# A change to a kernel

A Trainium2 kernel in raw Bass. Each change is traced through the code before it is run; then its result is given, and at the end why.

## The inputs

From the reference program:

~~~python
D_MODEL = 2048
BATCH = 1
SEQ = 256
DEPTH = 1
DEC_BATCH = 8
DEC_SEQ = 4
PAST_LEN = 2048
PAGE_SIZE = 128
LRU_WIDTH = D_MODEL // 2
POOL_WIDTH = D_MODEL - LRU_WIDTH
MIX_WIDTH = LRU_WIDTH + POOL_WIDTH
LRU_HEADS = 8
LRU_HEAD_DIM = LRU_WIDTH // LRU_HEADS
CONV_WIDTH = 4
LRU_C = 8.0
POOL_WINDOWS = (2, 4, 8, 16)
POOL_GROUPS = len(POOL_WINDOWS)
POOL_GROUP_DIM = POOL_WIDTH // POOL_GROUPS
POOL_HIST = max(POOL_WINDOWS) - 1
PEER_HEADS = 8
PEER_NKEYS = 128
PEER_EXPERTS = PEER_NKEYS * PEER_NKEYS
PEER_TOPK = 16
PEER_DKEY = 256
PEER_DHALF = PEER_DKEY // 2
PEER_BLOCK = 128
N_MOD = 6
EPS = 1e-6
kernel_name = 'hymba_rglru_pool_peer_adaln_step'
~~~

The reference program's inputs, by name, type and shape:

~~~text
x_prompt: float32 [1, 256, 2048]
x_sample: float32 [8, 4, 2048]
c_prompt: float32 [1, 2048]
c_sample: float32 [8, 2048]
state_conv: float32 [1, 8, 3, 1024]
state_lru: float32 [1, 8, 1024]
state_pool: float32 [1, 8, 15, 1024]
w_ada: float32 [1, 2048, 12288]
b_ada: float32 [1, 12288]
norm1_g: float32 [1, 2048]
w_in: float32 [1, 2048, 3072]
conv_w: float32 [1, 4, 1024]
conv_b: float32 [1, 1024]
lru_wa: float32 [1, 8, 128, 128]
lru_ba: float32 [1, 8, 128]
lru_wx: float32 [1, 8, 128, 128]
lru_bx: float32 [1, 8, 128]
lru_lambda: float32 [1, 1024]
pool_w: float32 [1, 4, 256, 256]
pool_b: float32 [1, 4, 256]
pool_scale: float32 [1, 1024]
gnorm_lru_g: float32 [1, 1024]
gnorm_pool_g: float32 [1, 1024]
w_out: float32 [1, 2048, 2048]
norm2_g: float32 [1, 2048]
peer_wq: float32 [1, 2048, 2048]
peer_keys: float32 [1, 8, 2, 128, 128]
peer_u: float32 [1, 16384, 2048]
peer_v: float32 [1, 16384, 2048]
final_g: float32 [2048]
~~~

## The kernel

This version passes the check below. Parts that the changes do not touch are left out, as marked.

~~~python
import numpy as np
import concourse.bass as bass
from concourse import mybir
from contextlib import ExitStack, contextmanager
F = mybir.dt.float32
FR = mybir.dt.float32r
BF = mybir.dt.bfloat16
I32 = mybir.dt.int32
U32 = mybir.dt.uint32
ALU = mybir.AluOpType
ACT = mybir.ActivationFunctionType
AX = mybir.AxisListType
P = 128
D = 2048
DC = D // P
SEQ = 256
NB, NS = 8, 4
TD = SEQ
# ... lines 19 to 25 left out
HEADS, TOPK = 8, 16
# ... lines 27 to 33 left out
PL = PAT + NB * PS
PAIRS = [(a, TOPK // (a + 1)) for a in range(8)]
NCAND = sum(n for _, n in PAIRS) + 8
TT = 3
RAW, SPL = 4, 2
NZ = 24
# ... lines 40 to 42 left out
FRONT = [("ada", 1, k) for k in range(DC)] + [("blk", 0, b, k) for b in range(4) for k in range(4)]
# ... lines 44 to 60 left out
_z, _out, _q = ([FRONT.index((k, n)) for n in range(m)] for k, m in (("z", NZ), ("o", DC), ("q", DC)))
SPECIAL = (_z[0], _z[1], _q[0], _q[1])
ZP = NZ + 2 * DC
EG = 8
NG = P // EG
# ... lines 66 to 76 stand in the diff
POOL_AT = [_z[10], _z[10], _z[10] + 1, _z[11] - 1, _z[11], _z[11], _z[11] + 1, _z[12]]
LRUW_AT = POOL_AT[7] + 1
CONV_AT = [_z[12], _z[12] + 1, _z[13], _z[13] + 1, _z[14] + 1, _z[15], _z[16], _z[16] + 1]
LRU_AT = [max(LRUW_AT + 3 + c, CONV_AT[c] + 2) for c in range(8)]
# ... lines 81 to 90 left out
def place(u):
    return NSPLIT + u - M0 if u >= M0 else sum(1 for v in SPLIT_UNITS if v < u)
# ... lines 93 to 98 left out
def rank(u):
    return u - sum(1 for v in SPECIAL if v < u) - sum(1 for v in AUX if v < u)
# ... lines 101 to 105 left out
def issue_at(u):
    if u in _z[2:]:
        return _z[_z.index(u) - 2] - 0.5
    return {_out[0]: _z[22] - 0.5, _out[1]: _z[23] - 0.5}.get(u, u)
ISSUES = sorted((u for u in range(NU) if u not in SPECIAL), key=issue_at)
# ... lines 111 to 144 left out
def tile_shape(i):
    return (P, HEADS) if i < TT - 1 else (P, HEADS * NB * NS // P)
# ... lines 147 to 157 left out
class Chain:
    def __init__(self, eng, sem):
        self.eng, self.sem, self.n, self.base = eng, sem, 0, None
    def done(self, ins):
        ins.then_inc(self.sem, 1)
        self.n += 1
    def wait(self):
        self.eng.wait_ge(self.sem, self.n if self.base is None else self.base + (self.n - self.start))
    def link(self, ins):
        self.done(ins)
        self.wait()
    @contextmanager
    def loop(self, first, end, per):
        count = end - first
        with self.eng.Fori(first, end) as i:
            self.start = self.n
            self.base = i * per + (self.n - first * per)
            yield i
            assert self.n - self.start == per, (self.n - self.start, per)
        self.n = self.start + count * per
        self.base = None
def at_least(eng, sem, value):
    if not isinstance(value, int) or value > 0:
        eng.wait_ge(sem, value)
# ... lines 182 to 185 left out
def hybrid_step(nc, w_stream, vecs_d, c_d, hist_d, x_d, lruw_d, poolw_d, keys_d,
                o_y, o_conv, o_lru, o_pool):
    ctx = ExitStack()
    with ctx:
        def sb(name, shape, dt=F, scope=None):
            return (scope or ctx).enter_context(nc.sbuf_tensor(name, shape, dt))
        def sem(name):
            return ctx.enter_context(nc.semaphore(name))
        raw = sb("raw", [P, RAW, 2048])
        w_hi = sb("w_hi", [P, SPL, 2048], FR)
        w_lo = sb("w_lo", [P, SPL, 2048], FR)
        act_hi = sb("act_hi", [P, DC, T], FR)
        act_lo = sb("act_lo", [P, DC, T], FR)
        x = sb("x", [P, DC, T])
        vecs = sb("vecs", [P, NV])
        mod = sb("mod", [P, 6, DC, NC])
        scale1 = sb("scale1", [P, DC, NC])
        scale2 = sb("scale2", [P, DC, NC])
        ones = sb("ones", [P, P])
        ident = sb("ident", [P, P])
        iota = sb("iota", [P, P])
        epsc = sb("epsc", [P, 1])
        rstd = sb("rstd", [P, 2, T])
        soft = sb("soft", [P, 6, LC])
        fix = sb("fix", [P, 2, HIST])
        o_cv = sb("o_cv", [P, LC, NC, CW - 1])
# ... lines 212 to 217 stand in the diff
        rows = sb("rows", [P, 2 * 2048 + 2 * TD])
        gw_pl = sb("gw_pl", [P, DC * T], FR)
        gw_lo = sb("gw_lo", [P, 2, EG, TD], FR)
        tail = sb("tail", [P, 2048 + 2 * 2048])
        gw_hi = gw_pl[:, 0:2 * EG * TD].rearrange("p (a e t) -> p a e t", e=EG, t=TD)
        prod = rows[:, 2 * 2048:].rearrange("p (a t) -> p a t", t=TD)
        picked = [rows[:, 0:2048], rows[:, 2048:2 * 2048]]
        gates0 = rows[:, 2048:2 * 2048].rearrange("p (k t) -> p k t", t=TD)
        y_out = rows[:, 0:DC * T].rearrange("p (c t) -> p c t", t=T)
        v_sum = tail[:, 0:2048]
        acc = tail[:, 2048:].rearrange("p (a d) -> p a d", d=D)
        gelq = tail[:, 0:DC * T].rearrange("p (k t) -> p k t", t=T)
# ... lines 230 to 239 stand in the diff
        def vec(name):
            o, w = VOFF[name]
            return vecs[:, o:o + w]
        at = [0]
        def carve(n):
            at[0] += n
            assert at[0] <= MIXN
# ... lines 247 to 250 left out
        assert ra_o == DC * T
# ... lines 252 to 275 left out
        own_raw = {_z[0]: view(ra_o, 2048), _z[1]: view(ra_o + 2048, 2048), _q[0]: view(wts_o, 2048), _q[1]: view(gate_o, 2048)}
        x_raw = x[:, :, :].rearrange("p c t -> p (c t)")
        def raw_of(u):
            if u in AUX:
                i = AUX.index(u) % XRAW
# ... lines 281 to 292 left out
        topf = view(carve(2 * HEADS * TOPK), HEADS, 2, TOPK)
        cand = view(carve(HEADS * NCAND), HEADS, NCAND)
        cidx = view(carve(HEADS * NCAND), HEADS, NCAND)
        cand2 = sc2[:, :, 0:NCAND]
        sel = view(carve(3 * P), 3, P)
        gsum = view(carve(HEADS), HEADS)
        best = view(carve(P), HEADS, TOPK)
        bpos = view(carve(P), HEADS, TOPK)
        bposf = view(carve(P), HEADS, TOPK)
        eidx = view(carve(P), HEADS, TOPK)
        eint = view(carve(P), P)
        eint2 = view(carve(P), P)
        assert at[0] <= ROUTEN
# ... lines 306 to 310 left out
        token = soft[:, 1, 0:2]
        loose = keysT[0:NB * NS]
        gelu_dram = nc.dram_tensor("gelus", (NG, P, EG, TD), F, kind="Internal").ap()
        samp_dram = nc.dram_tensor("gelus_sample", (NG, P, EG, SLOTS), F, kind="Internal").ap()
        samp_at = samp_dram.rearrange("g p k (t o) -> (g p k t) o", o=1)
        v_blocks = w_stream.rearrange("r p (k n) -> (r p k) n", n=2 * P)
        def gel_in(g):
            flat = act_hi[:, :, :].rearrange("p c t -> p (c t)").bitcast(F)
            return gw_lo[:, 1].bitcast(F) if g == 0 else flat[:, g % 2 * EG * TD:(g % 2 + 1) * EG * TD].rearrange("p (k t) -> p k t", t=TD)
        def gates_of_group(g):
            flat = act_lo[:, :, :].rearrange("p c t -> p (c t)").bitcast(F)
            return gates0 if g == 0 else flat[:, g % 2 * EG * TD:(g % 2 + 1) * EG * TD].rearrange("p (k t) -> p k t", t=TD)
# ... lines 323 to 328 left out
        pe_unit = sem("pe_unit")
# ... lines 330 to 344 left out
        lnorm_ready, lhi_ready, llo_ready = sem("lnorm_ready"), sem("lhi_ready"), sem("llo_ready")
        conv_ready, lru_mm, sig_ready, loga_ready = sem("conv_ready"), sem("lru_mm"), sem("sig_ready"), sem("loga_ready")
        tanh_ready, a_ready, var_ready, mult_ready = sem("tanh_ready"), sem("a_ready"), sem("var_ready"), sem("mult_ready")
# ... lines 348 to 354 stand in the diff
        rows_in = [sem("rows_in0"), sem("rows_in1")]
        fold_mm, acc_ready, turned = sem("fold_mm"), sem("acc_ready"), sem("turned")
        sel_ready = sem("sel_ready")
        zeros_ready, zero_out = sem("zeros_ready"), sem("zero_out")
        scattered = [sem("scattered0"), sem("scattered1")]
        gate_in = [sem("gate_in0"), sem("gate_in1")]
        gelu_out = [sem("gelu_out0"), sem("gelu_out1")]
# ... lines 362 to 374 left out
        def wait_raw(eng, u):
            if u in SPECIAL:
                eng.wait_ge(own_in[u], 16)
            elif u in AUX:
                eng.wait_ge(aux_in[AUX.index(u) % XRAW], 16 * (AUX.index(u) // XRAW + 1))
            else:
                eng.wait_ge(raw_in[slot(u)], 16 * (turn(u) + 1))
        block = ctx.enter_context(nc.Block())
        made = {}
        @block.sync
# ... lines 385 to 391 stand in the diff
                        sp.wait_ge(t_ready, 1)
                    if n >= XRAW:
                        sp.wait_ge(pe_unit, AUX[n - XRAW] + 1)
                    sp.dma_start(raw_of(u), w_stream[row(u)]).then_inc(aux_in[n % XRAW], 16)
                    continue
                if rank(u) >= RAW:
                    old = BY_RANK[rank(u) - RAW]
                    if plain(old):
                        sp.wait_ge(pe_unit, old + 1)
                    else:
                        sp.wait_ge(lo_ready, lows(old))
# ... lines 403 to 405 left out
                if u == _out[2]:
                    sp.wait_ge(pe_unit, AUX[-1] + 1)
                    sp.dma_start(x[:, :, :], x_d).then_inc(in_x, 16)
                if u == _out[9]:
                    sp.wait_ge(stat_ready, 3)
                    own(_q[0])
                    own(_q[1])
                k = FRONT[u] if u < M0 else ("expert",)
                if k[0] == "blk":
                    r = ORDER.index(("ada", k[1], 4 * k[3]))
                    sp.dma_start(raw[:, slot(u), :].rearrange("p (k n) -> p k n", n=512),
                                 w_stream[r:r + 4, :, 512 * k[2]:512 * k[2] + 512].rearrange("k p n -> p k n")
                                 ).then_inc(raw_in[slot(u)], 16)
                elif u >= V0:
                    g, j, h = v_slot(u)
                    r = row(v_unit(g) + 2 * j)
                    sp.dma_start(raw[:, slot(u), :].rearrange("p (a n) -> p a n", a=2),
                                 w_stream[r:r + 2, :, 1024 * h:1024 * h + 1024].rearrange("a p n -> p a n")
                                 ).then_inc(raw_in[slot(u)], 16)
                else:
                    sp.dma_start(raw[:, slot(u), :], w_stream[row(u)]).then_inc(raw_in[slot(u)], 16)
            sp.wait_ge(states_saved, 2)
            sp.dma_start(o_conv, o_cv[:, :, :, :]).then_inc(out_sem, 16)
            sp.wait_ge(hl_saved, 2)
            sp.dma_start(o_lru, o_hl[:, :, :]).then_inc(out_sem, 16)
            for q in range(NQ):
                c = slice(q * DC // NQ, (q + 1) * DC // NQ)
                sp.wait_ge(out_ready, q + 1)
                sp.dma_start(o_y[:, c], y_out[:, c, :]).then_inc(out_sem, 16)
            sp.wait_ge(out_sem, 16 * (2 + NQ))
            sp.wait_ge(pool_saved, 16)
        @block.gpsimd
        def _(pool):
            ch = Chain(pool, pool_steps)
# ... lines 440 to 445 stand in the diff
            nc.gpsimd.affine_select(out=ident[:, :], in_=ident[:, :], compare_op=ALU.not_equal, fill=1.0,
                                    base=0, pattern=[[-1, P]], channel_multiplier=1).then_inc(consts, 1)
            pool.wait_ge(in_hist, 16)
# ... lines 449 to 463 left out
            def new_lru_state():
                pool.wait_ge(scan_ready, LC)
                nc.gpsimd.tensor_copy(o_hl[:, :, 0], xc[:, :, SEQ - 1]).then_inc(hl_saved, 1)
# ... lines 467 to 498 stand in the diff
                    pool.indirect_dma_start(out=picked[s % 2][:, 2 * P * d:2 * P * (d + 1)], out_offset=None, in_=v_blocks,
                                            in_offset=bass.IndirectOffsetOnAxis(ap=at_row[:, s:s + 1], axis=0),
                                            element_offset=d * P * EG * 2 * P).then_inc(rows_in[s % 2], 16)
# ... lines 502 to 505 left out
            for b in range(2):
                pool.wait_ge(gelu_out[b], 32 * (NG // 2))
            for s in range(SLOTS):
                pool.indirect_dma_start(out=act_s[:, s:s + 1], out_offset=None, in_=samp_at,
                                        in_offset=bass.IndirectOffsetOnAxis(ap=at_gelu[:, s:s + 1], axis=0)
# ... lines 511 to 514 left out
        def _(dve):
            ch = Chain(dve, dve_steps)
            link = ch.link
            V = nc.vector
            def lo(u):
# ... lines 520 to 523 left out
                if old is not None:
                    dve.wait_ge(pe_unit, old + 1)
                V.tensor_tensor(w_lo[:, s, :], raw_of(u), w_hi[:, s, :].bitcast(F), ALU.subtract).then_inc(lo_ready, 1)
            def quarter_of(q):
                return slice(q * DC // NQ, (q + 1) * DC // NQ)
            def sample_scale(q, out, scale):
                c, n = quarter_of(q), DC // NQ
                os = out[:, c, SEQ:T].rearrange("p c (b t) -> p c b t", t=NS)
                link(V.tensor_tensor(os, os, scale[:, c, 1:].unsqueeze(3).to_broadcast([P, n, NB, NS]), ALU.mult))
            def sample_shift(q, out, shift):
                c, n = quarter_of(q), DC // NQ
                os = out[:, c, SEQ:T].rearrange("p c (b t) -> p c b t", t=NS)
                V.tensor_tensor(os, os, shift[:, c, 1:].unsqueeze(3).to_broadcast([P, n, NB, NS]), ALU.add).then_inc(t_ready, 1)
            def prompt_rows(q, out, scale, shift):
                for c in range(q * DC // NQ, (q + 1) * DC // NQ):
                    ch.done(V.tensor_scalar(out[:, c, 0:SEQ], out[:, c, 0:SEQ], scale[:, c, 0:1], shift[:, c, 0:1],
                                            ALU.mult, ALU.add))
            def rows_low(q, out, first):
# ... lines 542 to 544 left out
                V.tensor_tensor(act_lo[:, c, :], out[:, c, :], act_hi[:, c, :].bitcast(F), ALU.subtract).then_inc(alo_ready, 1)
# ... lines 546 to 549 left out
            V.reduce_sum(fold[:, :], ident[:, :].rearrange("p (q n) -> p n q", q=4), axis=AX.X).then_inc(fold_ready, 1)
            dve.wait_ge(in_x, 16)
            link(V.tensor_tensor(work1, x[:, :, :], x[:, :, :], ALU.mult))
            V.reduce_sum(rstd[:, 1, :], work1.rearrange("p c t -> p t c"), axis=AX.X).then_inc(sq_ready, 1)
            dve.wait_ge(in_vecs, 16)
            bias = vec("b_ada").rearrange("p (m b c) -> p m b c", m=6, b=4)
            def mod_part(m):
                j = event(m)
                dve.wait_ge(modT_done, j + 1)
                for b in range(4):
                    mt = bank(6 + m % 2).rearrange("p (c b n) -> p b c n", b=4, n=CPAD)[:, b, :, 0:NC]
                    V.tensor_tensor(mod[:, m, 4 * b:4 * b + 4, :], mt, bias[:, m, b, :].unsqueeze(2).to_broadcast([P, 4, NC]),
                                    ALU.add).then_inc(mod_ready, 1)
# ... lines 563 to 570 left out
            def shift_block(b):
# ... lines 572 to 574 left out
                V.tensor_tensor(mod[:, 0, c, :], mt, bias[:, 0, b, :].unsqueeze(2).to_broadcast([P, 4, NC]),
                                ALU.add).then_inc(mod_ready, 1)
# ... lines 577 to 593 left out
            def pooled(g, s, c0):
# ... lines 595 to 611 left out
                ch.wait()
# ... lines 613 to 647 left out
            def pool_out(c):
                dve.wait_ge(pool_saved, 16)
                dve.wait_ge(pool_mm, c + 1)
                V.tensor_scalar(y_pool[:, c, :], bank(2 + c % 2, T), vec("pool_b")[:, c:c + 1], vec("pool_s")[:, c:c + 1],
                                ALU.add, ALU.mult).then_inc(ypool_ready, 1)
# ... lines 653 to 670 left out
            def recurrence_input():
                dve.wait_ge(a_ready, 1)
                link(V.tensor_tensor(xc, ra, ra, ALU.mult))
                V.scalar_tensor_tensor(out=xc, in0=xc, scalar=1.0, in1=tanhs, op0=ALU.add, op1=ALU.mult).then_inc(var_ready, 1)
# ... lines 675 to 681 left out
            def scan(c):
                V.tensor_tensor_scan(xc[:, c, :], ra[:, c, :], ii[:, c, :], 0.0, ALU.mult, ALU.add).then_inc(scan_ready, 1)
# ... lines 684 to 700 left out
            def pool_low():
                dve.wait_ge(phi_ready, 1)
                dve.wait_ge(pnorm_ready, 1)
                V.tensor_tensor(pl_lo, y_pool, pl_hi.bitcast(F), ALU.subtract).then_inc(plo_ready, 1)
            def lru_norm():
# ... lines 706 to 710 left out
                def low(p):
# ... lines 712 to 714 left out
                    V.tensor_tensor(act_lo[:, c, :], y_lru[:, c, :], act_hi[:, c, :].bitcast(F), ALU.subtract).then_inc(llo_ready, 1)
# ... lines 716 to 734 left out
            for u in range(2 * DC, _out[0]):
                kind = FRONT[u - 1]
                if kind[0] == "z" and kind[1] < 16:
                    n = kind[1]
                    dst, start, step = (pcat, PAT, PS) if n < 8 else (ucat, CAT, CS)
                    dve.wait_ge(pe_unit, u)
# ... lines 741 to 762 left out
            def add_square(c, square):
                link(V.tensor_tensor(square, x[:, c, :], x[:, c, :], ALU.mult))
                n = V.tensor_tensor(rstd[:, 0, :], rstd[:, 0, :], square, ALU.add)
# ... lines 766 to 772 left out
            for c in range(DC):
                if c:
                    lo(next_split(_out[c]))
                dve.wait_ge(pe_unit, _out[c] + 1)
# ... lines 777 to 781 left out
            lo(_q[1])
            inv_std(4, rstd[:, 0, :])
            for q in range(NQ):
                c = quarter_of(q)
                V.tensor_tensor(work2[:, c, :], x[:, c, :], rstd[:, 0, :].unsqueeze(1).to_broadcast([P, DC // NQ, T]),
# ... lines 787 to 793 left out
            for n in range(DC):
                dve.wait_ge(pe_unit, _q[n] + 1)
                V.tensor_copy(qT[:, n, :], bank(n % 2, T)).then_inc(bank_free[n % 2], 1)
                if n < DC - 1:
                    lo(_q[n + 2] if n < DC - 2 else M0)
            mod_part(5)
            pos50 = iota[:, 0:NCAND]
            def top16(src, tmp, vals, idx):
                link(V.max(vals[:, 0:8], src))
                ch.done(V.max_index(idx[:, 0:8], vals[:, 0:8], src))
                link(V.match_replace(tmp, vals[:, 0:8], src, -3.0e38))
                link(V.max(vals[:, 8:16], tmp))
                ch.done(V.max_index(idx[:, 8:16], vals[:, 8:16], tmp))
            now = [0]
            def route(i):
                r, H = tile_shape(i)
                if i < TT - 1:
# ... lines 811 to 817 stand in the diff
                    yield 1.6
                ch.wait()
                V.tensor_scalar(topf[0:r, 0:H, 0, :], topi[0:r, 0:H, 0, :].bitcast(U32), float(P), None, ALU.mult).then_inc(lists_ready, 1)
# ... lines 821 to 826 stand in the diff
                                            topv[0:r, 0:H, 1, 0:n], ALU.add))
                    o += n
                link(V.tensor_tensor(cand[0:r, 0:H, o:], topv[0:r, 0:H, 0, 8:TOPK], topv[0:r, 0:H, 1, 0:1].to_broadcast([r, H, 8]), ALU.add))
                yield 2.4
                for h in range(H):
                    top16(cand[0:r, h, :], cand2[0:r, h % 2, :], best[0:r, h, :], bpos[0:r, h, :].bitcast(U32))
# ... lines 833 to 839 stand in the diff
                    link(V.tensor_tensor(eq[0:r], eq[0:r], cidx[0:r, h:h + 2, :].unsqueeze(2).to_broadcast([r, 2, TOPK, NCAND]), ALU.mult))
                    yield 3.7
                    link(V.reduce_sum(eidx[0:r, h:h + 2, :], eq[0:r], axis=AX.X))
                    yield 1.9
                link(V.tensor_copy(gsum[0:r, 0:H], best[0:r, 0:H, 0]))
                V.tensor_tensor(best[0:r, 0:H], best[0:r, 0:H], gsum[0:r, 0:H].unsqueeze(2).to_broadcast([r, H, TOPK]), ALU.subtract).then_inc(dif_ready, 1)
                made["dif", i] = now[0]
                k = H * TOPK
                e1, e2 = eint[0:r, 0:k].bitcast(I32), eint2[0:r, 0:k].bitcast(I32)
# ... lines 849 to 855 stand in the diff
                    cells(i)
                    yield 1.5
            def cells(i):
                group, where = bposf[:, :, :].rearrange("p h k -> p (h k)"), eidx[:, :, :].rearrange("p h k -> p (h k)")
                e1, e2 = eint[:, :].bitcast(I32), eint2[:, :].bitcast(I32)
                if i == 0:
                    link(V.tensor_tensor(sel[:, 2, :], ident[:, :], iota[:, :], ALU.mult))
# ... lines 863 to 875 stand in the diff
            def gates_of(i):
                r, H = tile_shape(i)
# ... lines 878 to 887 stand in the diff
                a, t1, m1, m2 = sel[:, 2, SLOTS:2 * SLOTS], sel[:, 0, 64:96], sel[:, 1, 64:96], sel[:, 2, 64:96]
                link(V.tensor_tensor(m1, fold[:, :], iota[:, 0:SLOTS], ALU.mult))
                link(V.reduce_sum(tok, m1, axis=AX.X))
                link(V.tensor_scalar(e2, e1, 3, None, ALU.logical_shift_right))
                link(V.tensor_scalar(e1, e1, EG - 1, None, ALU.bitwise_and))
                link(V.tensor_copy(gf, e2))
                link(V.tensor_copy(kf, e1))
                link(V.scalar_tensor_tensor(out=a, in0=i1, scalar=float(EG), in1=kf, op0=ALU.mult, op1=ALU.add))
                link(V.scalar_tensor_tensor(out=t1, in0=gf, scalar=float(P * EG), in1=a, op0=ALU.mult, op1=ALU.add))
                link(V.tensor_scalar(t1, t1, float(SLOTS), tok, ALU.mult, ALU.add))
                ch.done(V.tensor_copy(at_gelu, t1))
                ch.done(V.tensor_scalar(m1, gf, float(EG), float(4 * EG), ALU.mult, ALU.add))
                link(V.tensor_scalar(m2, gf, float(2 * EG), float(2 * EG), ALU.mult, ALU.add))
                link(V.tensor_tensor(m1, m1, m2, ALU.max))
                link(V.tensor_scalar(m1, m1, float(2 * P - EG), float(M0), ALU.min, ALU.add))
                link(V.scalar_tensor_tensor(out=m1, in0=m1, scalar=float(P * EG), in1=a, op0=ALU.mult, op1=ALU.add))
                ch.done(V.tensor_copy(at_row, m1))
                dve.wait_ge(sel_ready, TT)
                link(V.tensor_copy(gate_s, sel[:, 2, 0:SLOTS]))
                V.tensor_copy(tok, tok).then_inc(pick_ready, 1)
            def choose():
                for i in range(TT):
                    if i:
                        yield from until(made["lists", i - 1] + 2)
                    yield from route(i)
# ... lines 913 to 918 stand in the diff
                par, tile = g % 2, g * EG + k
                if k == 0:
                    dve.wait_ge(gate_in[par], 16 * (g // 2 + 1))
                    dve.wait_ge(gelu_in[par], 16 * (g // 2 + 1))
                src = gel_in(g)
                at_least(dve, gw_ready, tile - 1)
                V.tensor_tensor(prod[:, k % 2, :], src[:, k, :], gates_of_group(g)[:, k, :], ALU.mult).then_inc(prod_done, 1)
            def gated_low(g, k):
                par = g % 2
                dve.wait_ge(gwhi_ready, g * EG + k + 1)
                V.tensor_tensor(gw_lo[:, par, k, :], prod[:, k % 2, :], gw_hi[:, par, k, :].bitcast(F),
                                ALU.subtract).then_inc(gw_ready, 1)
            steps, left = choose(), 0.0
            for n in range(P):
                now[0] = n
                lo(M0 + n + 1)
                if GATE0_AT <= n < GATE0_AT + EG:
                    k = n - GATE0_AT
# ... lines 937 to 939 left out
                if n == GATE0_AT + EG:
                    gated_low(0, EG - 1)
                left = min(left + ROUTE_US, ROUTE_US)
                while left > 0:
                    cost = next(steps, None)
# ... lines 945 to 951 stand in the diff
                    link(V.tensor_tensor(act_s, act_s, gate_s, ALU.mult))
                at_least(dve, rows_used, s)
                dve.wait_ge(rows_in[s % 2], 16 * EG * (s // 2 + 1))
                if s == 0:
                    n = V.tensor_scalar(v_sum, picked[0], act_s[:, 0:1], None, ALU.mult)
                else:
                    n = V.scalar_tensor_tensor(out=v_sum, in0=picked[s % 2], scalar=act_s[:, s:s + 1], in1=v_sum,
                                               op0=ALU.mult, op1=ALU.add)
                n.then_inc(rows_used, 1)
            def add_pair(g, j):
                for t in range(2):
                    b = 2 * (j % 2) + t
                    at_least(dve, vbank_free[b], g * 2 + j // 2 if g < NG - 1 else (NG - 1) * 2)
                    if t == 0:
                        dve.wait_ge(vhalf_done, g * 4 + j + 1)
                    else:
                        dve.wait_ge(pe_unit, v_unit(g) + 2 * j + 2)
# ... lines 969 to 971 left out
                    else:
                        n = V.tensor_tensor(a, a, bank(2 + b), ALU.add)
                    n.then_inc(vbank_free[b] if g < NG - 1 else acc_ready, 1)
            def sample_residual():
# ... lines 976 to 978 left out
                link(V.tensor_tensor(tmp, out, mod[:, 5, :, 1:].unsqueeze(3).to_broadcast([P, DC, NB, NS]), ALU.mult))
                link(V.tensor_tensor(x[:, :, SEQ:T], x[:, :, SEQ:T], v_sum[:, 0:512].rearrange("p (c t) -> p c t", t=NB * NS), ALU.add))
            square = v_sum[:, 512:512 + T]
            def finish(c):
                j, k = divmod(c, 4)
                dve.wait_ge(turned, j + 1)
                V.scalar_tensor_tensor(out=x[:, c, 0:SEQ], in0=bank(j % 2 * 6 + k // 2, SEQ, k % 2 * SEQ), scalar=mod[:, 5, c, 0:1],
                                       in1=x[:, c, 0:SEQ], op0=ALU.mult, op1=ALU.add).then_inc(xnew_ready, 1)
                dve.wait_ge(xnew_ready, c + 1)
                add_square(c, square)
            for n in range(P):
                (g, j, h), k = v_slot(V0 + n), n % EG
                if n < P - 1:
                    lo(V0 + n + 1)
                tiles = (TILES0 if g == 0 else TILES)[k] if g < NG - 1 else ()
                for i in tiles:
                    gated(g + 1, i)
                if n in PICK_AT:
                    weigh_rows(PICK_AT.index(n))
# ... lines 998 to 1004 left out
                if n == 1:
                    for b in range(2):
                        dve.wait_ge(gelu_out[b], 32 * (NG // 2))
# ... lines 1008 to 1021 left out
        def _(act):
            ch = Chain(act, act_steps)
# ... lines 1024 to 1045 left out
            def block_rows(b):
                act.wait_ge(pe_unit, DC + 4 * b + 4)
                rows(b + 1)
            def part_rows(m):
                act.wait_ge(pe_unit, FRONT.index(("ada", m, DC - 1)) + 1)
# ... lines 1051 to 1114 left out
            for u in range(2 * DC, _out[0]):
# ... lines 1116 to 1121 left out
                kind = FRONT[u - 1]
                if kind[0] == "z" and kind[1] >= 16:
                    n = kind[1]
                    act.wait_ge(pe_unit, u)
# ... lines 1126 to 1140 left out
            hi(_q[0])
            hi(_q[1])
            stats(4, rstd[:, 0, :], D, 2)
            for q in range(NQ):
                act.wait_ge(xn_ready, q + 1)
                for c in range(q * DC // NQ, (q + 1) * DC // NQ):
                    ch.done(nc.scalar.activation(work2[:, c, 0:SEQ], work2[:, c, 0:SEQ], ACT.Identity,
                                                 scale=scale2[:, c, 0:1], bias=mod[:, 3, c, 0:1]))
                ch.wait()
                high_quarter(q, T2)
            hi(_q[2])
            act.wait_ge(alo_ready, L3)
            act.dma_start(keysT, keys_d).then_inc(in_keys, 16)
            for n in range(3, DC):
                hi(_q[n])
            part_rows(5)
            hi(M0)
            def score_rows(i):
                r, out = (P, sc) if i < TT - 1 else (T - (TT - 1) * P, loose)
                act.wait_ge(score_mm, i + 1)
                at_least(act, lists_ready, i * 2)
# ... lines 1162 to 1165 left out
                if i == TT - 1:
                    act.wait_ge(score_copied, TT)
                    for g in range(4):
                        act.dma_start(sc[32 * g:32 * g + 32, 0:4, :], loose[:, 4 * g:4 * g + 4, :]).then_inc(packed, 16)
            def exps(i):
                r, H = tile_shape(i)
                act.wait_ge(dif_ready, i + 1)
                nc.scalar.activation(best[0:r, 0:H], best[0:r, 0:H], ACT.Exp).then_inc(exp_ready, 1)
            def tile_gelu(n):
                if n >= 2 * EG and n % EG == 0:
                    act.wait_ge(gelu_out[n // EG % 2], 32 * (n // EG // 2))
                nc.scalar.activation(gelq[:, n % (2 * EG), :], bank(n % 2, T), ACT.Gelu_apprx_tanh).then_inc(bank_free[n % 2], 1)
            def store_gelus(g):
                wait_evacuated(act, ZP + (g + 1) * EG)
                q = gelq[:, g % 2 * EG:(g % 2 + 1) * EG, :]
                act.dma_start(gelu_dram[g], q[:, :, 0:TD]).then_inc(gelu_out[g % 2], 16)
# ... lines 1182 to 1193 stand in the diff
                act.wait_ge(prod_done, g * EG + k + 1)
                nc.scalar.activation(gw_hi[:, g % 2, k, :], prod[:, k % 2, :], ACT.Copy).then_inc(gwhi_ready, 1)
            score_rows(0)
            for n in range(P):
                hi(M0 + n + 1)
                act.wait_ge(pe_unit, M0 + n + 1)
# ... lines 1200 to 1202 left out
                for i in range(1, TT):
                    if n == made["lists", i - 1] + 1:
                        score_rows(i)
# ... lines 1206 to 1213 stand in the diff
                    act.wait_ge(gelu_out[0], 32)
                    load_gates(0)
                    load_gelus(0)
                if GATE0_AT <= n < GATE0_AT + EG:
                    gated_high(0, n - GATE0_AT)
            def scaled(c):
                act.wait_ge(xnew_ready, c + 1)
                nc.scalar.activation(y_out[:, c, :], x[:, c, :], ACT.Copy, scale=vec("final")[:, c:c + 1]).then_inc(xg_ready, 1)
            for n in range(P):
# ... lines 1223 to 1235 stand in the diff
                    load_gelus(g + 2)
                if g < NG - 1:
                    for i in (TILES0 if g == 0 else TILES)[k]:
# ... lines 1239 to 1246 left out
        def _(pe):
            mm = nc.tensor.matmul
            def project(u, slot, b, quarters=None, moved=0):
                s = slot % SPL
                pe.wait_ge(hi_ready, moved + (place(u) + 1))
                for c in range(DC):
                    w = slice(c * P, (c + 1) * P)
# ... lines 1254 to 1259 left out
                for c in range(DC):
                    w = slice(c * P, (c + 1) * P)
                    n = mm(bank(b, T), w_lo[:, s, w], act_hi[:, c, :], start=False, stop=c == DC - 1)
                n.then_inc(pe_unit, 1)
# ... lines 1264 to 1280 left out
            def ada_unit(u, m, k):
# ... lines 1282 to 1288 left out
                n.then_inc(pe_unit, 1)
# ... lines 1290 to 1298 left out
            def block_unit(u, j, k):
# ... lines 1300 to 1305 left out
                n.then_inc(pe_unit, 1)
# ... lines 1307 to 1312 left out
            def part(u, b, chunks, first, last, high, low, ready):
# ... lines 1314 to 1326 left out
                if last:
                    n.then_inc(pe_unit, 1)
# ... lines 1329 to 1373 left out
            for u in range(2 * DC, _out[0]):
                kind = FRONT[u]
# ... lines 1376 to 1404 left out
            for u in range(_out[1] + 1, _q[0]):
                kind = FRONT[u]
# ... lines 1407 to 1421 left out
            for u in range(_q[2], M0):
                kind = FRONT[u]
# ... lines 1424 to 1462 left out
            def second_product(u):
# ... lines 1464 to 1490 left out
                n.then_inc(pe_unit, 1)
# ... lines 1492 to 1553 left out
~~~

## The check

Each version is built for the chip and then run in the instruction-level simulator with its race detector on. The run must end, and the outputs must be finite and agree with the reference within bounds. A version can fail by a data race, a semaphore race, a deadlock, NaN or inf, wrong values, a read of memory that it has not written, or a refusal by the build. The simulator fills memory that was never written with NaN and refuses most reads of bytes that still belong to an earlier tile.

## Change 1, to the kernel above

~~~diff
--- before.py
+++ after.py
@@ -66,11 +66,12 @@
 EARLY = (0, 1, 2, 3)
 V0 = M0 + P
 NU = V0 + P
-ZERO_AT = 18
 ROUTE_US = 3.7
 GATE0_AT = 116
 TILES = ((0, 1), (2,), (3,), (4,), (5,), (6,), (7,), ())
 TILES0 = ((), (0,), (1, 2), (3, 4), (5, 6), (7,), (), ())
+LOAD_AT = 2
+NB8 = P // 8
 SLOTS = NB * NS
 PICK_AT = [12 + 3 * s for s in range(SLOTS)]
 FOLD_AT = P - 2 * EG
@@ -212,6 +213,7 @@
         o_hl = sb("o_hl", [P, LC, NC])
         csil = sb("csil", [P, DC, CPAD])
         fold = sb("fold", [P, CPAD])
+        zeros = sb("zeros", [P, P])
         MIXN = 19456
         with ExitStack() as early:
             mix = sb("mix", [P, MIXN], F, early)
@@ -230,10 +232,10 @@
         spare = tail[:, DC * T:]
         cell = spare[:, 0:2 * P].bitcast(I32).rearrange("p (i s) -> p i s", s=P)
         gate_of = spare[:, 2 * P:4 * P].rearrange("p (i s) -> p i s", s=P)
-        zeros = spare[:, 4 * P:4 * P + EG * TD // 2]
+        same = spare[:, 4 * P:12 * P].rearrange("p (a b) -> p a b", b=P)
         ROUTEN = 2 * 2048 + 2 * TD + DC * T + 2 * EG * TD
-        gates_dram = nc.dram_tensor("gates_dense", (NG, P, EG, TD), F, kind="Internal").ap()
-        gate_cells = gates_dram.rearrange("g p k (t o) -> (g p k t) o", o=1)
+        gate_cells = nc.dram_tensor("gates_dense", (NG * P * EG * TD + P * TD, 1), F, kind="Internal").ap()
+        gates_dram = gate_cells[0:NG * P * EG * TD].rearrange("(g p k t) o -> g p k (t o)", p=P, k=EG, t=TD)
         ps = ctx.enter_context(nc.psum_tensor("ps", [P, 4096], F))
         def bank(b, n=512, at=0):
             return ps[:, b * 512 + at:b * 512 + at + n]
@@ -348,7 +350,7 @@
         soft_a = sem("soft_a")
         scan_ready, hl_saved = sem("scan_ready"), sem("hl_saved")
         score_mm, score_copied, lists_ready = sem("score_mm"), sem("score_copied"), sem("lists_ready")
-        cidx_ready, cidx_used = sem("cidx_ready"), sem("cidx_used")
+        total_ready = sem("total_ready")
         dif_ready, exp_ready = sem("dif_ready"), sem("exp_ready")
         packed = sem("packed")
         pick_ready, act_in, rows_used = sem("pick_ready"), sem("act_in"), sem("rows_used")
@@ -385,7 +387,15 @@
         def _(sp):
             def own(u):
                 sp.dma_start(own_raw[u], w_stream[row(u)]).then_inc(own_in[u], 16)
+            def clear_gates(g):
+                if g == 0:
+                    sp.wait_ge(zeros_ready, 1)
+                sp.dma_start(gates_dram[g].rearrange("p k t -> p (k t)").rearrange("p (a b) -> p a b", b=P),
+                             zeros[:, :].unsqueeze(1).to_broadcast([P, EG * TD // P, P])).then_inc(zero_out, 16)
+            clears = [u for u in ISSUES if u >= _q[2]][:NG]
             for u in ISSUES:
+                if u in clears:
+                    clear_gates(clears.index(u))
                 if u in AUX:
                     n = AUX.index(u)
                     if n == 0:
@@ -440,6 +450,7 @@
             nc.gpsimd.memset(csil[:, :, NC:], 0.0).then_inc(consts, 1)
             nc.gpsimd.memset(ones[:, :], 1.0).then_inc(consts, 1)
             nc.gpsimd.memset(epsc[:, :], EPS).then_inc(consts, 1)
+            nc.gpsimd.memset(zeros[:, :], 0.0).then_inc(zeros_ready, 1)
             nc.gpsimd.iota(iota[:, :], pattern=[[1, P]], base=0, channel_multiplier=0,
                            allow_small_or_imprecise_dtypes=True).then_inc(consts, 1)
             ch.link(nc.gpsimd.memset(ident[:, :], 0.0))
@@ -467,32 +478,16 @@
                 nc.gpsimd.tensor_copy(o_hl[:, :, 1:], by_seq(xc_f, CAT, CS)[:, :, :, NS - 1]).then_inc(hl_saved, 1)
             new_states()
             new_lru_state()
-            def pair_indices(i):
-                r, H = tile_shape(i)
-                pool.wait_ge(lists_ready, i * 2 + 2)
-                if i == 0:
-                    nc.gpsimd.memset(zeros, 0.0).then_inc(zeros_ready, 1)
-                at_least(pool, cidx_used, i)
-                for a, n in PAIRS:
-                    o = sum(m for b, m in PAIRS if b < a)
-                    nc.gpsimd.tensor_tensor(cidx[0:r, 0:H, o:o + n], topf[0:r, 0:H, 0, a:a + 1].to_broadcast([r, H, n]),
-                                            topf[0:r, 0:H, 1, 0:n], ALU.add).then_inc(cidx_ready, 1)
-                nc.gpsimd.tensor_tensor(cidx[0:r, 0:H, NCAND - 8:], topf[0:r, 0:H, 0, 8:TOPK],
-                                        topf[0:r, 0:H, 1, 0:1].to_broadcast([r, H, 8]), ALU.add).then_inc(cidx_ready, 1)
-            for i in range(TT):
-                pair_indices(i)
-            def scatter_gates(h):
-                for i in range(TT - 1):
-                    at_least(pool, scattered[i], 16 * TOPK * h)
-                    for s in range(TOPK * h, TOPK * (h + 1)):
-                        pool.indirect_dma_start(out=gate_cells,
-                                                out_offset=bass.IndirectOffsetOnAxis(ap=cell[:, i, s:s + 1], axis=0),
-                                                in_=gate_of[:, i, s:s + 1], in_offset=None, compute_op=ALU.add
-                                                ).then_inc(scattered[i], 16)
-            pool.wait_ge(sel_ready, TT - 1)
-            pool.wait_ge(zero_out, 16 * 2 * NG)
-            for h in range(HEADS):
-                scatter_gates(h)
+            def scatter_gates(i, b):
+                pool.wait_ge(total_ready, i * NB8 + b + 1)
+                for s in range(8 * b, 8 * b + 8):
+                    pool.indirect_dma_start(out=gate_cells,
+                                            out_offset=bass.IndirectOffsetOnAxis(ap=cell[:, i, s:s + 1], axis=0),
+                                            in_=gate_of[:, i, s:s + 1], in_offset=None).then_inc(scattered[i], 16)
+            pool.wait_ge(zero_out, 16 * NG)
+            for i in range(TT - 1):
+                for b in range(NB8):
+                    scatter_gates(i, b)
             def pick_rows(s):
                 at_least(pool, rows_used, s - 1)
                 for d in range(EG):
@@ -811,7 +806,6 @@
                     dve.wait_ge(score_copied, i + 1)
                 else:
                     dve.wait_ge(packed, 64)
-                at_least(dve, cidx_ready, i * 9)
                 for n in range(2 * H):
                     h, p = n // 2, n % 2
                     top16(sc[0:r, n, :], sc2[0:r, n % 2, :], topv[0:r, h, p, :], topi[0:r, h, p, :].bitcast(U32))
@@ -821,6 +815,15 @@
                 made["lists", i] = now[0]
                 V.tensor_copy(topf[0:r, 0:H, 1, :], topi[0:r, 0:H, 1, :].bitcast(U32)).then_inc(lists_ready, 1)
                 yield 0.9
+                dve.wait_ge(lists_ready, i * 2 + 2)
+                o = 0
+                for a, n in PAIRS:
+                    ch.done(V.tensor_tensor(cidx[0:r, 0:H, o:o + n], topf[0:r, 0:H, 0, a:a + 1].to_broadcast([r, H, n]),
+                                            topf[0:r, 0:H, 1, 0:n], ALU.add))
+                    o += n
+                ch.done(V.tensor_tensor(cidx[0:r, 0:H, o:], topf[0:r, 0:H, 0, 8:TOPK],
+                                        topf[0:r, 0:H, 1, 0:1].to_broadcast([r, H, 8]), ALU.add))
+                yield 2.0
                 o = 0
                 for a, n in PAIRS:
                     ch.done(V.tensor_tensor(cand[0:r, 0:H, o:o + n], topv[0:r, 0:H, 0, a:a + 1].to_broadcast([r, H, n]),
@@ -833,7 +836,6 @@
                     yield 1.4
                 ch.wait()
                 link(V.tensor_copy(bposf[0:r, 0:H], bpos[0:r, 0:H].bitcast(U32)))
-                dve.wait_ge(cidx_ready, i * 9 + 9)
                 for h in range(0, H, 2):
                     link(V.tensor_tensor(eq[0:r], pos50[0:r].unsqueeze(1).unsqueeze(1).to_broadcast([r, 2, TOPK, NCAND]),
                                          bposf[0:r, h:h + 2, :].unsqueeze(3).to_broadcast([r, 2, TOPK, NCAND]), ALU.is_equal))
@@ -849,7 +851,7 @@
                 link(V.tensor_copy(e1, eidx[0:r, 0:H].rearrange("p h k -> p (h k)")))
                 ch.done(V.tensor_scalar(e2, e1, 7, None, ALU.logical_shift_right))
                 link(V.tensor_scalar(e1, e1, P - 1, None, ALU.bitwise_and))
-                V.tensor_copy(sel[0:r, 0, 0:k], e2).then_inc(cidx_used, 1)
+                ch.done(V.tensor_copy(sel[0:r, 0, 0:k], e2))
                 ch.done(V.tensor_copy(sel[0:r, 1, 0:k], e1))
                 yield 1.5
                 if i < TT - 1:
@@ -863,13 +865,13 @@
                     link(V.reduce_sum(token[:, 0:1], sel[:, 2, :], axis=AX.X))
                     ch.done(V.tensor_scalar(token[:, 1:2], token[:, 0:1], float(P), None, ALU.add))
                 ch.wait()
-                dve.wait_ge(cidx_used, i + 1)
                 link(V.tensor_scalar(e2, e1, 3, None, ALU.logical_shift_right))
                 ch.done(V.tensor_copy(group, e2))
                 link(V.tensor_scalar(where, sel[:, 0, :], float(EG * TD), token[:, i:i + 1], ALU.mult, ALU.add))
                 link(V.scalar_tensor_tensor(out=where, in0=sel[:, 1, :], scalar=float(TD), in1=where, op0=ALU.mult, op1=ALU.add))
                 link(V.scalar_tensor_tensor(out=where, in0=group, scalar=float((P - 1) * EG * TD), in1=where, op0=ALU.mult, op1=ALU.add))
-                link(V.tensor_copy(cell[:, i], where))
+                link(V.tensor_scalar(group, iota[:, :], float(TD), token[:, i:i + 1], ALU.mult, ALU.add))
+                link(V.tensor_scalar(group, group, float(NG * P * EG * TD), None, ALU.add))
             def until(unit):
                 while now[0] < unit:
                     yield None
@@ -878,10 +880,24 @@
                 dve.wait_ge(exp_ready, i + 1)
                 link(V.reduce_sum(gsum[0:r, 0:H], best[0:r, 0:H], axis=AX.X))
                 link(V.reciprocal(gsum[0:r, 0:H], gsum[0:r, 0:H]))
-                out = gate_of[:, i, :] if i < TT - 1 else sel[0:r, 2, 0:H * TOPK]
-                V.tensor_tensor(out.rearrange("p (h k) -> p h k", k=TOPK), best[0:r, 0:H],
+                V.tensor_tensor(sel[0:r, 2, 0:H * TOPK].rearrange("p (h k) -> p h k", k=TOPK), best[0:r, 0:H],
                                 gsum[0:r, 0:H].unsqueeze(2).to_broadcast([r, H, TOPK]), ALU.mult).then_inc(sel_ready, 1)
                 made["sel", i] = now[0]
+            def shared_cells(i, b):
+                where, mine = eidx[:, :, :].rearrange("p h k -> p (h k)"), slice(8 * b, 8 * b + 8)
+                aside, earlier = bposf[:, :, :].rearrange("p h k -> p (h k)"), TOPK * (8 * b // TOPK)
+                seen, away = eint2[:, 0:8], eint2[:, 8:16]
+                at_least(dve, total_ready, i * NB8 + b)
+                link(V.tensor_tensor(same, where[:, mine].unsqueeze(2).to_broadcast([P, 8, P]),
+                                     where.unsqueeze(1).to_broadcast([P, 8, P]), ALU.is_equal))
+                if earlier:
+                    link(V.reduce_max(seen, same[:, :, 0:earlier], axis=AX.X))
+                    link(V.tensor_tensor(away, aside[:, mine], where[:, mine], ALU.subtract))
+                    link(V.tensor_tensor(away, away, seen, ALU.mult))
+                    link(V.tensor_tensor(away, away, where[:, mine], ALU.add))
+                ch.done(V.tensor_copy(cell[:, i, mine], away if earlier else where[:, mine]))
+                link(V.tensor_tensor(same, same, sel[:, 2, :].unsqueeze(1).to_broadcast([P, 8, P]), ALU.mult))
+                V.reduce_sum(gate_of[:, i, mine], same, axis=AX.X).then_inc(total_ready, 1)
             def sample_picks():
                 e1, e2 = eint[:, 0:SLOTS].bitcast(I32), eint2[:, 0:SLOTS].bitcast(I32)
                 i1, gf, kf = sel[:, 0, 0:SLOTS], sel[:, 0, SLOTS:2 * SLOTS], sel[:, 1, SLOTS:2 * SLOTS]
@@ -913,6 +929,11 @@
                     yield from until(made["dif", i] + 2)
                     gates_of(i)
                     yield 0.8
+                    if i < TT - 1:
+                        dve.wait_ge(sel_ready, i + 1)
+                        for b in range(NB8):
+                            shared_cells(i, b)
+                            yield 4.4
                 sample_picks()
                 yield 3.7
             def gated(g, k):
@@ -945,7 +966,7 @@
                     if cost is None:
                         break
                     left -= cost
-            assert next(steps, "end") == "end" and made["sel", TT - 1] + 2 < GATE0_AT - 60
+            assert next(steps, "end") == "end" and made["sel", TT - 1] + 2 < GATE0_AT - 20
             def weigh_rows(s):
                 if s == 0:
                     dve.wait_ge(act_in, 16 * SLOTS)
@@ -1182,12 +1203,6 @@
                 act.dma_start(samp_dram[g], q[:, :, TD:T]).then_inc(gelu_out[g % 2], 16)
             def load_gates(g):
                 act.dma_start(gates_of_group(g), gates_dram[g]).then_inc(gate_in[g % 2], 16)
-            def clear_gates(g):
-                if g == 0:
-                    act.wait_ge(zeros_ready, 1)
-                for h in range(2):
-                    act.dma_start(gates_dram[g, :, h * EG // 2:(h + 1) * EG // 2, :], zeros.rearrange("p (k t) -> p k t", t=TD)
-                                  ).then_inc(zero_out, 16)
             def load_gelus(g):
                 act.dma_start(gel_in(g), gelu_dram[g]).then_inc(gelu_in[g % 2], 16)
             def gated_high(g, k):
@@ -1206,8 +1221,6 @@
                 for i in range(TT):
                     if n == made["dif", i] + 1:
                         exps(i)
-                if ZERO_AT <= n < ZERO_AT + NG:
-                    clear_gates(n - ZERO_AT)
                 if n == GATE0_AT - 3:
                     for i in range(TT - 1):
                         act.wait_ge(scattered[i], 16 * HEADS * TOPK)
@@ -1223,13 +1236,14 @@
                 (g, j, h), k = v_slot(V0 + n), n % EG
                 if n < P - 1:
                     hi(V0 + n + 1)
-                if k == 0 and g < NG - 2:
+                if n == 0:
+                    act.wait_ge(gelu_out[1], 32)
+                    act.wait_ge(pe_unit, V0)
+                    load_gates(1)
+                    load_gelus(1)
+                if k == LOAD_AT and g < NG - 2:
                     act.wait_ge(gw_ready, (g + 1) * EG)
-                    if g == 0:
-                        act.wait_ge(gelu_out[1], 32)
-                        act.wait_ge(pe_unit, V0)
-                        load_gates(1)
-                        load_gelus(1)
+                    if g == NG - 4:
                         for b in range(2):
                             act.wait_ge(gelu_out[b], 32 * (NG // 2))
                     load_gates(g + 2)
~~~

### Trace

1. Hunks in order.
 - Constants: `ZERO_AT` goes; `LOAD_AT = 2` and `NB8 = 16` arrive.
 - A private `zeros` [128,128] appears; the old one in `spare` becomes `same` [128,8,128]. `gate_cells` gains P*TD extra DRAM cells.
 - Semaphores: `cidx_ready` and `cidx_used` go; `total_ready` arrives.
 - SP: `clear_gates` moves here from ACT. Pool: early memset of `zeros`.
 - Pool: `pair_indices` is removed; scatters become plain writes per (tile, 8 slots).
 - DVE: `cidx` is built here; `cells` makes a set-aside address; `shared_cells` is new; the assert margin goes from 60 to 20.
 - ACT: group 1 loads at n == 0; group g+2 loads at k == 2; the `gelu_out` wait moves to g == NG-4.

2. Space. Printed SBUF bytes per partition: raw 32768, w_hi and w_lo 32768, act_hi and act_lo 36864, x 18432, mod and scales 4608, ones/ident/iota 1536, rstd 2304, small ones (epsc, soft, fix, o_cv, o_hl) 1468, csil and fold 2176 (CPAD 32, from P/4), mix 77824. That is 210748; with `zeros` 512 it is 211260. Against about 208 KiB (about 212,800 bytes), about 1,540 bytes remain for `vecs`, or about 385 columns. NV is left out; `b_ada` takes 96 columns. A refusal is not shown, though the margin is thin. `same`: `tail` is 6144, `spare` starts at 4608 and holds 1536 = 12*128, so `spare[4P:12P]` ends exactly at the end.

3. Clears. `gates_dram` is 16 groups of 128*8*256 = 262144, in total 4194304 cells. Each clear writes [128,16,128] from a step-0 source; a DMA source may repeat. `clears` takes 16 units, the first waits `zeros_ready` ≥ 1, met by the early memset. Sixteen clears give `zero_out` 256, matched by `pool.wait_ge(zero_out, 16 * NG)`. The full total means all landed, so intermediate mixing is harmless. Extra cells are never cleared; does anything read them? `load_gates` reads `gates_dram[g]` only, so no.

4. Addresses. `where` = token + TD*k + group and row terms, below 4194304. `group` becomes slot*256 + token + 4194304, at most 4227071, inside the 4227072 cells and below 2^24, hence exact in fp32. Each set-aside cell is unique to a slot and token.

5. Duplicates. The Trainium skill's DMA page says duplicate scatter indices lose writers. Is every plain scatter target unique? Within one head the 16 candidates are distinct pairs of sub-keys. For b = 0 and 1, `earlier` = 0; b = 2 and 3 give 16; b = 15 gives 112. A slot whose address occurred in an earlier head has `seen` = 1 and goes to `aside`; the first occurrence keeps `where`. `same * sel` sums all 128 gates of that address, so the kept slot writes the full total. Tiles 0 and 1 differ by token 128. The 256 unordered writes therefore touch different bytes, and the former per-head `scattered` wait is not needed.

6. Ordering in `shared_cells`. `dve.wait_ge(sel_ready, i + 1)` covers `sel[:, 2]`. `where` and `group` were closed by links. The `cell` copy is counted with `ch.done`; the following link waits for it, so the later `total_ready` increment also covers `cell`. The next b waits `total_ready` ≥ i*16+b before rewriting `same`; at i=1, b=0 that is 16. `eint2` is reused after `group` had been copied from e2, and the next `route` starts after all 16 blocks. Pool waits 1, 2, ..., 32 in the same order as DVE makes them. `scattered[i]` reaches 16*128 = 2048, which ACT awaits.

7. `cidx` on DVE. Two `lists_ready` increments per tile match `i * 2 + 2`, so both `topf` halves have landed. Nine `ch.done` writes precede later links, which cover them before the `eq` multiply. The lost `cidx_used` is replaced by `ch.done`, covered by `ch.wait()` in `cells`.

8. Removed waits: `cidx_ready` also ordered DVE after Pool's `new_lru_state`, which reads `xc` in mix memory. Could DVE's later route buffers overlap `xc` with no order left? The first `topv`, `cand` and `bpos` writes already preceded that wait. The views of `xc` and any other `hl_saved` waiter lie in left-out lines, so this remains unsettled and not a shown fault.

9. The build assert, with 3.7 per unit. Tile 0: 16*1.6 + 0.9 + 2.0 + 2.4 + 8*1.4 + 4*(3.7+1.9) = 64.5 puts `dif` at n=17; after two 1.5 steps, `until` resumes at n=19. Gates and blocks cost 0.8 + 16*4.4 = 71.2, to n=38. Tile 1: `dif` falls at n=55, resume at 57, blocks end at n=76. Tile 2 (H=2): 20.1 more puts `dif` at 81 and `sel` at 83. Then 85 < 96 holds, and `sample_picks` ends soon after, so the generator is exhausted. ACT issues `exps` at dif+1, before DVE resumes at dif+2, so no cycle.

10. ACT loads. At n=0, `pe_unit` ≥ V0 frees act_hi/act_lo; group 1 fills half 1. At n=2 group 2 fills half 0 after `gw_ready` ≥ 8. Is group 2's gelu store known complete now that the full wait comes only at g = 12? `tile_gelu` at group 14 waits `gelu_out[0]` ≥ 224, covering groups 0 to 12 of that parity; at group 15 it waits `gelu_out[1]` ≥ 224, covering 1 to 13. Thus groups 2 to 13 are closed on ACT's own stream, and g == 12 waits 256 on both before loading 14, with 15 following.

11. Slot reuse: loading g+2 overwrites the half of group g, whose products finished by `gw_ready` (g+1)*8. DVE first gates group 1 at k=1, after the n=0 load; group g+1 was requested at k=2 of V group g-1. No circular wait appears. At g=13, group 15 loads in time for V group 14.

12. `acc` later overwrites `cell` and `gate_of`. Pool's scatter reads finish before ACT's `scattered` waits, then `gate_in` reaches DVE before `acc` is written. That chain is intact.

13. Weighing: no printed line yields a fault. The riskiest new access is the unordered plain scatter, closed by `seen` selecting `aside`; the delayed gelu wait is closed by `tile_gelu`'s waits. The leftovers are the unseen `xc` alias (a possible data race) and the `vecs` size. The forecast is a pass.

Verdict before the run: it passes the check (chance of passing: 76 in 100).

### Result

The version passed the check. It also gave the right result on a Trainium2 chip.

## Why change 1 passed

A near version failed with a data race:

~~~text
RaceCondition: Single-core race (core 0)
WRITE(gates_dense) without proper synchronization with prior op WRITE(gates_dense) that updates scattered0 to 128, but this WRITE only waited on scattered0 >= 0. Both are SDMA packets (numbered per (queue, engine) ring, over the whole run, in the order their producers registered them): prior is packet #8 on SWDGE queue 0 (qPoolDynamic) engine 8; current is packet #21 on SWDGE queue 0 (qPoolDynamic) engine 8: same ring (engine 8), but no packet from #8 up to (not including) #21 carries DMB or WB, and a bit on the later packet itself orders nothing before it. Remedy: DMB or WB on the earlier pac [cut]
[cut]
~~~

From that version to this one (the hunks that bear on the fault; one other is left out):

~~~diff
--- before.py
+++ after.py
@@ -235,6 +235,6 @@
         same = spare[:, 4 * P:12 * P].rearrange("p (a b) -> p a b", b=P)
         ROUTEN = 2 * 2048 + 2 * TD + DC * T + 2 * EG * TD
-        gates_dram = nc.dram_tensor("gates_dense", (NG, P, EG, TD), F, kind="Internal").ap()
-        gate_cells = gates_dram.rearrange("g p k (t o) -> (g p k t) o", o=1)
+        gate_cells = nc.dram_tensor("gates_dense", (NG * P * EG * TD + P * TD, 1), F, kind="Internal").ap()
+        gates_dram = gate_cells[0:NG * P * EG * TD].rearrange("(g p k t) o -> g p k (t o)", p=P, k=EG, t=TD)
         ps = ctx.enter_context(nc.psum_tensor("ps", [P, 4096], F))
         def bank(b, n=512, at=0):
@@ -871,5 +871,6 @@
                 link(V.scalar_tensor_tensor(out=where, in0=sel[:, 1, :], scalar=float(TD), in1=where, op0=ALU.mult, op1=ALU.add))
                 link(V.scalar_tensor_tensor(out=where, in0=group, scalar=float((P - 1) * EG * TD), in1=where, op0=ALU.mult, op1=ALU.add))
-                link(V.tensor_copy(cell[:, i], where))
+                link(V.tensor_scalar(group, iota[:, :], float(TD), token[:, i:i + 1], ALU.mult, ALU.add))
+                link(V.tensor_scalar(group, group, float(NG * P * EG * TD), None, ALU.add))
             def until(unit):
                 while now[0] < unit:
@@ -885,7 +886,15 @@
             def shared_cells(i, b):
                 where, mine = eidx[:, :, :].rearrange("p h k -> p (h k)"), slice(8 * b, 8 * b + 8)
+                aside, earlier = bposf[:, :, :].rearrange("p h k -> p (h k)"), TOPK * (8 * b // TOPK)
+                seen, away = eint2[:, 0:8], eint2[:, 8:16]
                 at_least(dve, total_ready, i * NB8 + b)
                 link(V.tensor_tensor(same, where[:, mine].unsqueeze(2).to_broadcast([P, 8, P]),
                                      where.unsqueeze(1).to_broadcast([P, 8, P]), ALU.is_equal))
+                if earlier:
+                    link(V.reduce_max(seen, same[:, :, 0:earlier], axis=AX.X))
+                    link(V.tensor_tensor(away, aside[:, mine], where[:, mine], ALU.subtract))
+                    link(V.tensor_tensor(away, away, seen, ALU.mult))
+                    link(V.tensor_tensor(away, away, where[:, mine], ALU.add))
+                ch.done(V.tensor_copy(cell[:, i, mine], away if earlier else where[:, mine]))
                 link(V.tensor_tensor(same, same, sel[:, 2, :].unsqueeze(1).to_broadcast([P, 8, P]), ALU.mult))
                 V.reduce_sum(gate_of[:, i, mine], same, axis=AX.X).then_inc(total_ready, 1)
~~~

The likeliest break was the scatter. Pool now issues 256 plain `indirect_dma_start` writes into `gate_cells` with no `scattered` wait between them. Several heads of one token may pick the same expert.

In the near version, `link(V.tensor_copy(cell[:, i], where))` gave every such slot the same cell. Its message names two writes of `gates_dense`. The prior one brings `scattered0` to 128, which is the eighth scatter of tile 0 (8 × 16), and the later one waited only for 0. The later slot is not named; likely it is one in another head with the same address.

Rule, from the DMA skill page and the message: one engine or queue does not order a DMA's write after an earlier DMA's write of the same bytes; a wait for the full completion count does.

Here, from b = 2 on, `cell[:, i, mine]` takes `away`, which equals `aside` wherever `seen` is 1 and `where` otherwise. A repeat therefore goes to its own cell, slot × 256 + token + 4194304, in the 32768 added cells. The first head to use an address keeps `where` and carries the whole sum, so no two scatters share bytes.

The kernel before change 1 sent repeats to one cell too, protected by `at_least(pool, scattered[i], 16 * TOPK * h)`. Both duplicates in the near version carried the same total, so its values on a chip would likely have been right; no chip run of it is shown.

The trace in hindsight. The forecast was right. Step 5 decided it: distinct candidates within a head, and `seen` moving repeats from earlier heads (`earlier` = 16 at b = 2 and 112 at b = 15).

One sentence of step 11 is false at g = 0: group 0 lies in `gw_lo[:, 1]` and `gates0`, so loading group 2 overwrites no half that held group 0; what frees the `act_hi` and `act_lo` halves there is the wait for `pe_unit` ≥ V0. Its conclusion stands. Step 5 leans on "duplicate scatter indices lose writers", which the page states for one DMA; here each scatter's 128 partitions have different tokens, so the ordering of separate DMAs decides.

The recounts hold: 211260 bytes, 4227071 as the last cell, 71.2 per tile of gates and blocks, `sel` at 83 and 85 < 96, 224 and 256 on `gelu_out`.

Steps 2 (`NV`) and 8 (the place of `xc`) rested on left-out lines. The pass settles that the build found space and that the detector saw no race over `xc`.

To carry over. When accumulating scatters with waits become unordered plain scatters, check that no two separate DMAs can name the same destination element, repeats across heads included, even if both would write the same value.
